# Two-layer trunk mixing retention, differential attention and a gated linear recurrence

A Trainium2 kernel in Tile, and a series of changes to it. Each change is traced through the code, then its result is given.

Each layer streams its weights through `wp` in chunks, splits them into a rounded float32r part and a residual, and runs projection passes of up to four PSUM banks in `run_pass`. Each bank is emptied by an `evac` function into tiles from the 77 `up` slots of [128, 512]. Normalisation, rotary tables, attention, the recurrence, retention and the gating are generators in the queue `side`; `pump` advances only its head, once after every second step of a pass. The per-token `rstd` is not applied to the activations `h` but to the projected results. Scheduler-tracked dependencies between reads and writes of a tile order the engines and DMAs, and tiles wait for slots in the order of their first writes.

## The inputs

The reference program's inputs, by name, type and shape:

~~~text
x: float32 [1, 512, 2048]
positions: int32 [1, 512]
pre_norm_g: float32 [2, 2048]
w_in: float32 [2, 2048, 6656]
diff_lambda_q1: float32 [2, 64]
diff_lambda_k1: float32 [2, 64]
diff_lambda_q2: float32 [2, 64]
diff_lambda_k2: float32 [2, 64]
diff_subln_g: float32 [2, 128]
lru_conv_w: float32 [2, 4, 768]
lru_conv_b: float32 [2, 768]
lru_wa: float32 [2, 8, 96, 96]
lru_ba: float32 [2, 768]
lru_wx: float32 [2, 8, 96, 96]
lru_bx: float32 [2, 768]
lru_lambda: float32 [2, 768]
w_out: float32 [2, 2048, 2048]
post_norm_g: float32 [2, 2048]
~~~

## The kernel

This version passes the check below.

~~~python
import math
from collections import deque
from itertools import chain
from contextlib import ExitStack
from fractions import Fraction
import numpy as np
import concourse.bass as bass
import concourse.tile as tile
from concourse import mybir
from concourse._compat import with_exitstack
F32 = mybir.dt.float32
F32R = mybir.dt.float32r
I32 = mybir.dt.int32
BF16 = mybir.dt.bfloat16
AF = mybir.ActivationFunctionType
ALU = mybir.AluOpType
AX = mybir.AxisListType
PSUM = bass.MemoryType.PSUM
DRAM = bass.MemoryType.DRAM
P = 128
DM = 2048
S = 512
DEPTH = 2
NK = DM // P
NT = S // P
D_MIX = 2048
RET_H = 6
DIFF_H = 4
LRU_W = 768
LRU_T = LRU_W // P
BW = 96
EPS = 1e-6
NU = 77
WBUFS = 3
NWARM = 9
NPOOL = 4
LEAD, SLEAD, RLEAD, NLEAD = 4, 8, 6, 2
DEFER = 3
HP = 300
XLEAD = {0: 0, 1: 1, 2: 2, 4: 3, 5: 4, 6: 5}
C_RQ, C_RV, C_RG, C_DQ, C_DK, C_DV, C_DG, C_LX = 0, 1536, 2304, 3072, 3584, 4096, 4608, 5120
PP_G, PP_CW, PP_CB, PP_BA, PP_BX, PP_LAM, PP_SUB, PP_SB, PP_N = 0, 16, 40, 46, 52, 58, 64, 65, 69
CP_INV, CP_SGN, CP_KW, CP_KD, CP_G1, CP_G2, CP_N = 0, 1, 2, 8, 14, 20, 26
CM_ID, CM_RET, CM_DIFF, CM_N = 0, 128, 256, 768
_INV_RET = [
    1065353216, 1063071321, 1061099790, 1059396409, 1057924709, 1056341746, 1054144565, 1052246229,
    1050606087, 1049189025, 1047353397, 1045237791, 1043409929, 1041830679, 1040466226, 1038387316,
    1036350251, 1034590252, 1033069632, 1031712886, 1029442674, 1027481237, 1025786578, 1024322413,
    1022704600, 1020518671, 1018630055, 1016998312, 1015588504, 1013719326, 1011614550, 1009796049,
    1008224885, 1006867417, 1004756202, 1002729568, 1000978578, 999465745, 998072996, 995814407,
    993863012, 992177030, 990720361, 989067887, 986893149, 985014201, 983390812, 981988222,
    980085658, 977991660, 976182470, 974619350, 973268833, 971125476, 969109218, 967367195,
    965862107, 964433539, 962186513, 960245111, 958567761, 957118550, 955431585, 953267991,
]
_INV_DIFF = [
    1065353216, 1061157137, 1058010522, 1054337179, 1050798235, 1047712803, 1043732615, 1040747895,
    1036831949, 1033475085, 1030116802, 1026341397, 1023510243, 1019364175, 1016180025, 1012562930,
    1008981770, 1005959600, 1001931932, 998911607, 995049016, 991652109, 988353832, 984533390,
    981668463, 977573004, 974350870, 970790693, 967166816, 964208661, 960132947, 957076594,
]
def _pieces(scale, bits, count):
    rest = Fraction(62831853071795864769252867665590057683943387987502, 10 ** 49) * scale
    unit = Fraction(2) ** int(rest).bit_length()
    out = []
    for _ in range(count):
        unit /= 2 ** bits
        q = rest // unit * unit
        rest -= q
        out.append(float(q))
    return out
class Pass:
    def __init__(self, form, wsrc, kts, banks, act, evac, defer=False):
        self.form, self.wsrc, self.kts = form, wsrc, kts
        self.banks, self.act, self.evac, self.defer = banks, act, evac, defer
@with_exitstack
def tile_hybrid_trunk(ctx, tc, x, xt, pos, ppar, lamqk, w_in, gw, w_out, postg, cp, cm, out):
    nc = tc.nc
    V, A, G, T = nc.vector, nc.scalar, nc.gpsimd, nc.tensor
    ctx.enter_context(tc.manual_schedule(engines={mybir.EngineType.SP}))
    const = ctx.enter_context(tc.tile_pool(name="const", bufs=1))
    up = ctx.enter_context(tc.tile_pool(name="up", bufs=NU))
    wp = ctx.enter_context(tc.tile_pool(name="wp", bufs=WBUFS))
    tp = ctx.enter_context(tc.tile_pool(name="tp", bufs=8))
    pb = ctx.enter_context(tc.tile_pool(name="pb", bufs=4, space=PSUM))
    pm = ctx.enter_context(tc.tile_pool(name="pm", bufs=3, space=PSUM))
    pa = ctx.enter_context(tc.tile_pool(name="pa", bufs=1, space=PSUM))
    dp = ctx.enter_context(tc.tile_pool(name="dp", bufs=1, space=DRAM))
    uid = [0]
    def nm(s):
        uid[0] += 1
        return f"{s}_{uid[0]}"
    def U(s, dt=F32):
        return up.tile([P, S], dt, tag="u", name=nm(s))
    def tiny(s, n):
        t = tp.tile([P, 32], F32, tag="tiny", name=nm(s))
        return t[:, :n]
    def SM(s):
        return pm.tile([P, S], F32, tag="sm", name=nm(s))
    x2 = x.rearrange("b s d -> (b s) d")
    out2 = out.rearrange("b s d -> (b s) d")
    xs = dp.tile([S, DM], F32, name="xs")
    cmt = const.tile([P, CM_N], F32, name="cmt")
    cpt = const.tile([P, CP_N], F32, name="cpt")
    ident = cmt[:, CM_ID:CM_ID + P]
    mret = cmt[:, CM_RET:CM_RET + P]
    pp = []
    for l in range(DEPTH):
        pp.append(const.tile([P, PP_N], F32, name=f"pp{l}"))
    nc.scalar.dma_start(pp[0], ppar[0])
    mhalf = const.tile([P, 8], F32, name="mhalf")
    G.memset(mhalf, -0.5)
    ones = const.tile([P, 1], F32, name="ones")
    G.memset(ones, 1.0)
    A.activation(ones, ones, AF.Identity)
    ones2 = const.tile([P, 1], F32, name="ones2")
    passes = []
    chunk_list = []
    chunk_tiles = {}
    loaded = [0]
    last_copy = [None]
    def load_chunk(i):
        p, c = chunk_list[i]
        raw = wp.tile([P, 2, S], F32, tag="raw", name=nm("raw"))
        hi = wp.tile([P, 2, S], F32R, tag="whi", name=nm("whi"))
        lo = wp.tile([P, 2, S], F32R, tag="wlo", name=nm("wlo"))
        src = p.wsrc[c].rearrange("p (k c) -> p k c", k=2)
        for a, b in (((0, 1), (1, 2)) if i == 0 else ((0, 2),)):
            if i == 0:
                load_xt(a)
            nc.sync.dma_start(raw[:, a:b, :], src[:, a:b, :])
            last_copy[0] = A.copy(hi[:, a:b, :], raw[:, a:b, :])
            V.tensor_tensor(lo[:, a:b, :], raw[:, a:b, :], hi[:, a:b, :], op=ALU.subtract)
        chunk_tiles[i] = (hi, lo)
    def ensure(i):
        while loaded[0] <= min(i, len(chunk_list) - 1):
            with tc.high_priority(HP):
                load_chunk(loaded[0])
            loaded[0] += 1
    side = deque()
    def pump(n=1):
        for _ in range(n):
            for g in list(side)[:1]:
                try:
                    next(g)
                except StopIteration:
                    side.remove(g)
    def drain():
        while side:
            pump()
    cbase = [0]
    def run_pass(p):
        nb = len(p.banks)
        ps = {b: pb.tile([P, S], F32, tag="big", name=nm("big")) for b in p.banks}
        nch = len(p.kts) // 2
        base = cbase[0]
        cbase[0] += nch
        cnt = {b: 0 for b in p.banks}
        total = len(p.kts) * 3
        def mm(c, b):
            hi, lo = chunk_tiles[base + c]
            for kk in range(2):
                ah, al = p.act[p.kts[2 * c + kk]]
                for wt, at in ((hi, ah), (hi, al), (lo, ah)):
                    if p.form == "A":
                        lhsT, rhs = wt[:, kk, b * P:(b + 1) * P], at
                    else:
                        lhsT, rhs = at[:, b * P:(b + 1) * P], wt[:, kk, :]
                    T.matmul(ps[b], lhsT=lhsT, rhs=rhs, start=(cnt[b] == 0), stop=(cnt[b] == total - 1))
                    cnt[b] += 1
            if cnt[b] == total:
                with tc.high_priority(HP):
                    p.evac(b, ps[b])
        order = []
        rest = 0
        if p.defer:
            order += [(c, b) for c in range(DEFER) for b in p.banks[:2]]
            order += [(c, b) for b in p.banks[2:] for c in range(DEFER)]
            rest = DEFER
        tail = nch - (2 if nb == 4 else 3)
        for c in range(rest, tail):
            order += [(c, b) for b in p.banks]
        for b in p.banks:
            order += [(c, b) for c in range(tail, nch)]
        for n, (c, b) in enumerate(order):
            ensure(base + max(c, n // nb) + 2)
            mm(c, b)
            if n % 2 == 1:
                pump()
        for c in range(nch):
            del chunk_tiles[base + c]
    cos_r = const.tile([P, S], F32, name="cos_r")
    sin_r = const.tile([P, S], F32, name="sin_r")
    cos_d = const.tile([P, S], F32, name="cos_d")
    sin_d = const.tile([P, S], F32, name="sin_d")
    magic = 12582912.0
    def tables():
        pi_ = U("posi", I32)
        nc.sync.dma_start(pi_, pos.rearrange("b s -> (b s)").partition_broadcast(P))
        nc.sync.dma_start(cpt, cp)
        nc.sync.dma_start(pp[1], ppar[1])
        r = U("ang")
        V.tensor_copy(r, pi_)
        V.tensor_scalar(r, r, cpt[:, CP_INV:CP_INV + 1], None, op0=ALU.mult)
        yield
        tau = 2.0 * math.pi
        def turns(src, unit):
            k = U("turn")
            V.tensor_scalar(k, src, 1.0 / unit, magic, op0=ALU.mult, op1=ALU.add)
            V.tensor_scalar(k, k, -magic, None, op0=ALU.add)
            return k
        def take(k, piece):
            V.scalar_tensor_tensor(r, k, -piece, r, op0=ALU.mult, op1=ALU.add)
        pA = _pieces(32768, 10, 6)
        pB = _pieces(1, 8, 6)
        pC = _pieces(1, 16, 3)
        k1 = turns(r, tau * 32768)
        take(k1, pA[0])
        take(k1, pA[1])
        yield
        k2 = turns(r, tau)
        take(k2, pB[0])
        take(k2, pB[1])
        take(k1, pA[2])
        yield
        k3 = turns(r, tau)
        take(k3, pC[0])
        take(k2, pB[2])
        take(k1, pA[3])
        yield
        k4 = turns(r, tau)
        take(k4, pC[0])
        take(k4, pC[1])
        take(k3, pC[1])
        yield
        for k, q in ((k2, pB[3]), (k1, pA[4]), (k2, pB[4]), (k1, pA[5]), (k2, pB[5]), (k3, pC[2]), (k4, pC[2])):
            take(k, q)
        lim = 3.1415925
        V.tensor_scalar(r, r, lim, -lim, op0=ALU.min, op1=ALU.max)
        yield
        rc = U("rc")
        V.scalar_tensor_tensor(rc, r, -1.0, r, op0=ALU.mult, op1=ALU.max)
        V.tensor_scalar(rc, rc, -1.0, math.pi / 2, op0=ALU.mult, op1=ALU.add)
        yield
        yield from lead(SLEAD)
        sg = cpt[64:128, CP_SGN:CP_SGN + 1]
        with tc.issue_after(last_copy[0].ins):
            A.activation(sin_r[0:64, :], r[0:64, :], AF.Sin)
            A.activation(sin_r[64:128, :], r[0:64, :], AF.Sin, scale=-1.0)
            A.activation(cos_r[0:64, :], rc[0:64, :], AF.Sin)
            A.activation(cos_r[64:128, :], rc[0:64, :], AF.Sin)
            A.activation(sin_d[0:64, :], r[64:128, :], AF.Sin, scale=sg)
            A.activation(sin_d[64:128, :], r[64:128, :], AF.Sin, scale=sg)
            A.activation(cos_d[0:64, :], rc[64:128, :], AF.Sin)
            A.activation(cos_d[64:128, :], rc[64:128, :], AF.Sin)
        yield
    ssx = const.tile([P, NT, 4], F32, name="ssx")
    ssy = const.tile([P, NT, 4], F32, name="ssy")
    msy = const.tile([P, NT], F32, name="msy")
    rstd = const.tile([P, NT], F32, name="rstd")
    junk = const.tile([P, S], F32, name="junk")
    lamneg = const.tile([P, DEPTH], F32, name="lamneg")
    lruc = const.tile([P, DEPTH, LRU_T], F32, name="lruc")
    subg = const.tile([P, DEPTH], F32, name="subg")
    def rsqrt_mean(dst, src, n, w):
        t = tiny("ms", w)
        V.tensor_scalar(t, src, 1.0 / n, EPS, op0=ALU.mult, op1=ALU.add)
        G.tensor_tensor(dst, t, mhalf[:, :w], op=ALU.pow)
    def layer_params(l):
        lam_init = 0.8 - 0.6 * math.exp(-0.3 * l)
        lq = U("lq")
        nc.sync.dma_start(lq[:, :256], lamqk[l].partition_broadcast(P))
        d = tiny("dots", 2)
        for j in range(2):
            V.tensor_tensor(lq[:, 256 + 64 * j:320 + 64 * j], lq[:, 128 * j:128 * j + 64],
                            lq[:, 128 * j + 64:128 * j + 128], op=ALU.mult)
            V.tensor_reduce(d[:, j:j + 1], lq[:, 256 + 64 * j:320 + 64 * j], op=ALU.add, axis=AX.X)
        yield
        two = tiny("two", 8)
        V.memset(two, 2.0)
        log2e = 1.4426950408889634
        V.tensor_scalar(d, d, log2e, None, op0=ALU.mult)
        e = tiny("e", 2)
        G.tensor_tensor(e, two[:, :2], d, op=ALU.pow)
        yield
        V.tensor_tensor(lamneg[:, l:l + 1], e[:, 1:2], e[:, 0:1], op=ALU.subtract)
        V.tensor_scalar(lamneg[:, l:l + 1], lamneg[:, l:l + 1], -lam_init, None, op0=ALU.add)
        V.tensor_scalar(subg[:, l:l + 1], pp[l][:, PP_SUB:PP_SUB + 1], 1.0 - lam_init, None, op0=ALU.mult)
        lam = pp[l][:, PP_LAM:PP_LAM + LRU_T]
        na = tiny("na", LRU_T)
        V.tensor_scalar(na, lam, -1.0, None, op0=ALU.mult)
        V.tensor_tensor(na, na, lam, op=ALU.min)
        V.tensor_scalar(na, na, log2e, None, op0=ALU.mult)
        u = tiny("u", LRU_T)
        G.tensor_tensor(u, two[:, :LRU_T], na, op=ALU.pow)
        yield
        den = tiny("den", LRU_T)
        V.tensor_scalar(den, u, 2.0, None, op0=ALU.add)
        V.reciprocal(den, den)
        V.tensor_tensor(u, u, den, op=ALU.mult)
        s2 = tiny("s2", LRU_T)
        V.tensor_tensor(s2, u, u, op=ALU.mult)
        acc = tiny("acc", LRU_T)
        V.tensor_scalar(acc, s2, 1.0 / 19, 1.0 / 17, op0=ALU.mult, op1=ALU.add)
        for n in (15, 13, 11, 9, 7, 5, 3, 1):
            V.tensor_tensor(acc, acc, s2, op=ALU.mult)
            V.tensor_scalar(acc, acc, 1.0 / n, None, op0=ALU.add)
        V.tensor_tensor(acc, acc, u, op=ALU.mult)
        mn = tiny("mn", LRU_T)
        V.tensor_scalar(mn, lam, 0.0, None, op0=ALU.min)
        V.scalar_tensor_tensor(acc, acc, -2.0, mn, op0=ALU.mult, op1=ALU.add)
        V.tensor_scalar(lruc[:, l, :], acc, 8.0, None, op0=ALU.mult)
        yield
    def layer_rstd(st):
        ss = tiny("ss", NT)
        V.tensor_reduce(ss, ssx, op=ALU.add, axis=AX.X)
        rsqrt_mean(rstd, ss, DM, NT)
        yield
        ps = SM("rsb")
        for tb in range(NT):
            rb = tp.tile([P, P], F32, tag="rb", name=nm("rb"), bufs=2)
            V.tensor_copy(rb, rstd[:, tb:tb + 1].to_broadcast([P, P]))
            T.transpose(ps[:, tb * P:(tb + 1) * P], rb, ident)
        st["rsb"] = U("rsb")
        V.tensor_copy(st["rsb"], ps)
        yield
    prepared = [False]
    def lead(n):
        for _ in range(n):
            yield
    def ready():
        prepared[0] = True
        yield
    def wait_ready():
        while not prepared[0]:
            yield
    def scale_tables(st):
        yield from wait_ready()
        for name, table in (("cos_d", cos_d), ("sin_d", sin_d), ("cos_r", cos_r), ("sin_r", sin_r)):
            st[name] = U(name)
            V.tensor_tensor(st[name], table, st["rsb"], op=ALU.mult)
            if name[0] == "s":
                yield
        st["turned"] = 0
    def rope(st, raw, dst, key, kind):
        while st["turned"] is None:
            yield
        t2 = U("rt2")
        if kind == "ret":
            cos, sin = st["cos_r"], st["sin_r"]
            swaps, w = ((0, 64), (64, 0)), 64
        else:
            cos, sin = st["cos_d"], st["sin_d"]
            swaps, w = ((0, 32), (32, 0), (64, 96), (96, 64)), 32
        for a, b in swaps:
            V.tensor_tensor(t2[b:b + w, :], raw[a:a + w, :], sin[a:a + w, :], op=ALU.mult)
            if w == 32 and a == 32:
                yield
        V.tensor_tensor(raw, raw, cos, op=ALU.mult)
        V.tensor_tensor(raw, raw, t2, op=ALU.add)
        st["turned"] += 1
        if st["turned"] == 8:
            del st["cos_d"], st["sin_d"]
        elif st["turned"] == 20:
            del st["cos_r"], st["sin_r"]
        if kind == "ret":
            dst[key] = raw
        yield
        if kind != "ret":
            yield from stack(st, raw, key, kind)
    def stack(st, nat, h, kind):
        lo_, hi_ = slice(0, 64), slice(64, 128)
        s0, s1 = U("st", F32R), U("st", F32R)
        if kind == "dq":
            A.copy(s0[lo_, :], nat[lo_, :])
            A.copy(s1[hi_, :], nat[hi_, :])
            V.tensor_tensor(s0[hi_, :], nat[lo_, :], s0[lo_, :], op=ALU.subtract)
            V.tensor_tensor(s1[lo_, :], nat[hi_, :], s1[hi_, :], op=ALU.subtract)
            st["dqs"][h] = (s0, s1)
        else:
            A.copy(s0[lo_, :], nat[lo_, :])
            A.copy(s1[hi_, :], nat[hi_, :])
            A.copy(s0[hi_, :], nat[lo_, :])
            A.copy(s1[lo_, :], nat[hi_, :])
            k0, k1 = U("kl", F32R), U("kl", F32R)
            G.memset(k0[hi_, :].bitcast(F32), 0.0)
            G.memset(k1[lo_, :].bitcast(F32), 0.0)
            V.tensor_tensor(k0[lo_, :], nat[lo_, :], s0[lo_, :], op=ALU.subtract)
            V.tensor_tensor(k1[hi_, :], nat[hi_, :], s1[hi_, :], op=ALU.subtract)
            st["dks"][h] = (s0, s1, k0, k1)
        yield
    def evac_rope(st, ps, dst, key, kind):
        raw = U("qk")
        A.copy(raw, ps)
        side.append(rope(st, raw, dst, key, kind))
    def diff_attention(l, st):
        dv = st["dv"]
        st["dod"] = {}
        units = [(i, h) for i in range(NT) for h in range(DIFF_H)]
        s0s, s1s, wts, accs, pws = {}, {}, {}, {}, {}
        def stage_a(i, h):
            n = (i + 1) * P
            if h == 0:
                s0s[i] = tiny("s0", 4)
                s1s[i] = tiny("s1", 4)
            mx = tiny("mx", 2)
            prob = []
            sc = []
            for c in range(2):
                ps = SM("sc")
                sc.append(ps)
                blk = slice(i * P, (i + 1) * P)
                qs, ks, kl = st["dqs"][h][c], st["dks"][h][c], st["dks"][h][2 + c]
                T.matmul(ps[:, :n], lhsT=qs[:, blk], rhs=ks[:, :n], start=True, stop=False)
                T.matmul(ps[:, :n], lhsT=qs[:, blk], rhs=kl[:, :n], start=False, stop=True)
            for c in range(2):
                V.tensor_tensor_reduce(out=sc[c][:, :n], in0=sc[c][:, :n],
                                       in1=cmt[:, CM_DIFF + S - n:CM_DIFF + S], scale=1.0, scalar=-3e38,
                                       op0=ALU.add, op1=ALU.max, accum_out=mx[:, c:c + 1])
            V.tensor_scalar(mx, mx, -0.125, None, op0=ALU.mult)
            for c, sums in ((0, s0s[i]), (1, s1s[i])):
                p = U("pr")
                A.activation(p[:, :n], sc[c][:, :n], AF.Exp, bias=mx[:, c:c + 1], scale=0.125,
                             accum_out=sums[:, h:h + 1])
                prob.append(p)
            cc = tiny("cc", 1)
            V.reciprocal(cc, s1s[i][:, h:h + 1])
            V.scalar_tensor_tensor(cc, cc, lamneg[:, l:l + 1], s0s[i][:, h:h + 1], op0=ALU.mult, op1=ALU.mult)
            V.scalar_tensor_tensor(prob[0][:, :n], prob[1][:, :n], cc, prob[0][:, :n], op0=ALU.mult, op1=ALU.add)
            pws[i, h] = prob[0]
        def stage_b(i, h):
            n = (i + 1) * P
            w = pws.pop((i, h))
            ps = SM("wT")
            for kb in range(i + 1):
                T.transpose(ps[:, kb * P:(kb + 1) * P], w[:, kb * P:(kb + 1) * P], ident)
            wt = U("wT")
            A.copy(wt[:, :n], ps[:, :n])
            wts[i, h] = wt
        def stage_c(i, h):
            if h == 0:
                accs[i] = pa.tile([P, S], F32, tag="acc", name=nm("acc"))
            wt = wts.pop((i, h))
            for kb in range(i + 1):
                T.matmul(accs[i][:, h * P:(h + 1) * P], lhsT=wt[:, kb * P:(kb + 1) * P],
                         rhs=dv[kb][:, h * P:(h + 1) * P], start=(kb == 0), stop=(kb == i))
            if h == DIFF_H - 1:
                o = U("dod")
                V.tensor_copy(o, accs[i])
                sq = U("dsq")
                A.activation(sq, accs[i], AF.Square)
                ss = tiny("dss", 4)
                V.tensor_reduce(ss, sq.rearrange("p (h e) -> p h e", h=DIFF_H), op=ALU.add, axis=AX.X)
                r0 = tiny("r0", 4)
                V.reciprocal(r0, s0s[i])
                V.tensor_tensor(ss, ss, r0, op=ALU.mult)
                V.tensor_tensor(ss, ss, r0, op=ALU.mult)
                f = tiny("df", 4)
                rsqrt_mean(f, ss, P, 4)
                V.tensor_tensor(f, f, r0, op=ALU.mult)
                o3 = o.rearrange("p (h e) -> p h e", h=DIFF_H)
                V.tensor_tensor(o3, o3, f[:, :, None].to_broadcast([P, DIFF_H, P]), op=ALU.mult)
                st["dod"][i] = o
        A.activation(ones2, ones, AF.Exp)
        yield
        for n in range(len(units) + 2):
            if n < len(units):
                stage_a(*units[n])
            if 0 <= n - 1 < len(units):
                stage_b(*units[n - 1])
            if 0 <= n - 2 < len(units):
                stage_c(*units[n - 2])
            yield
            if n < 4 or units[min(n, 15)][0] >= 2:
                yield
    def evac_dv(st):
        def f(tb, ps):
            t = U("dv")
            A.activation(t, ps, AF.Identity, scale=rstd[:, tb:tb + 1])
            st["dv"][tb] = t
        return f
    def silu_gate(ps, tb, width, name):
        s = U(name)
        A.activation(s[:, :width], ps, AF.Sigmoid, scale=rstd[:, tb:tb + 1])
        return s
    def evac_dg(st):
        def f(tb, ps):
            s = silu_gate(ps, tb, S, "dgs")
            V.scalar_tensor_tensor(s, ps, rstd[:, tb:tb + 1], s, op0=ALU.mult, op1=ALU.mult)
            st["dg"][tb] = s
        return f
    def diff_final(l, st):
        for tb in range(NT):
            V.tensor_tensor(st["dod"][tb], st["dod"][tb], st["dg"][tb], op=ALU.mult)
        yield
        for h in range(DIFF_H):
            ps = SM("dT")
            for tb in range(NT):
                T.transpose(ps[:, tb * P:(tb + 1) * P], st["dod"][tb][:, h * P:(h + 1) * P], ident)
            hi, lo = U("mhi", F32R), U("mlo", F32R)
            A.activation(hi, ps, AF.Identity, scale=subg[:, l:l + 1])
            V.scalar_tensor_tensor(lo, ps, subg[:, l:l + 1], hi, op0=ALU.mult, op1=ALU.subtract)
            st["mix"][6 + h] = (hi, lo)
            yield
    def lru_half(l, st, hf):
        pr = pp[l]
        wts = []
        for g in range(2):
            raw, hi, lo = U("gwr"), U("gwh", F32R), U("gwl", F32R)
            nw = 4 * BW
            nc.sync.dma_start(raw[:BW, :nw], gw[l, hf, g])
            A.copy(hi[:BW, :nw], raw[:BW, :nw])
            V.tensor_tensor(lo[:BW, :nw], raw[:BW, :nw], hi[:BW, :nw], op=ALU.subtract)
            wts.append((hi, lo))
        yield
        xc, xh, xl = [], [], []
        x4h, x4l = U("x4h", F32R), U("x4l", F32R)
        for j in range(3):
            t = 3 * hf + j
            lx = st["lx"][t]
            cw = [pr[:, PP_CW + 4 * t + q:PP_CW + 4 * t + q + 1] for q in range(4)]
            c = U("xc")
            V.tensor_scalar(c, lx, cw[3], pr[:, PP_CB + t:PP_CB + t + 1], op0=ALU.mult, op1=ALU.add)
            for q in (2, 1, 0):
                d = 3 - q
                V.scalar_tensor_tensor(c[:, d:], lx[:, :S - d], cw[q], c[:, d:], op0=ALU.mult, op1=ALU.add)
            h = U("xh", F32R)
            A.copy(h, c)
            A.copy(x4h[32 * j:32 * j + 32, :], c[BW:P, :])
            lo = U("xl", F32R)
            V.tensor_tensor(lo[:BW, :], c[:BW, :], h[:BW, :], op=ALU.subtract)
            V.tensor_tensor(x4l[32 * j:32 * j + 32, :], c[BW:P, :], h[BW:P, :], op=ALU.subtract)
            xc.append(c), xh.append(h), xl.append(lo)
            yield
        xh.append(x4h), xl.append(x4l)
        gates = [[U("gt") for _ in range(3)] for _ in range(2)]
        for g in range(2):
            wh, wl = wts[g]
            for b in range(4):
                ps = SM("gate")
                cols = slice(b * BW, (b + 1) * BW)
                for n, (wt, at) in enumerate(((wh, xh[b]), (wh, xl[b]), (wl, xh[b]))):
                    T.matmul(ps[:BW, :], lhsT=wt[:BW, cols], rhs=at[:BW, :], start=(n == 0), stop=(n == 2))
                if b < 3:
                    bcol = (PP_BA, PP_BX)[g] + 3 * hf + b
                    A.activation(gates[g][b][:BW, :], ps[:BW, :], AF.Sigmoid, bias=pr[:BW, bcol:bcol + 1])
                else:
                    bcol = PP_SB + 2 * g + hf
                    for j in range(3):
                        A.activation(gates[g][j][BW:P, :], ps[32 * j:32 * j + 32, :], AF.Sigmoid,
                                     bias=pr[32 * j:32 * j + 32, bcol:bcol + 1])
                yield
        for j in range(3):
            G.tensor_tensor(gates[1][j], gates[1][j], xc[j], op=ALU.mult)
        nms, as_ = [], []
        for j in range(3):
            t = 3 * hf + j
            c = lruc[:, l, t:t + 1]
            a = U("la")
            A.activation(a, gates[0][j], AF.Exp, scale=c)
            th = U("lt")
            A.activation(th, gates[0][j], AF.Tanh, scale=c)
            a2 = gates[0][j]
            G.tensor_tensor(a2, a, a, op=ALU.mult)
            V.scalar_tensor_tensor(a2, a2, 1.0, th, op0=ALU.add, op1=ALU.mult)
            nms.append(a2), as_.append(a)
            yield
        for j in range(3):
            t = 3 * hf + j
            A.activation(nms[j], nms[j], AF.Sqrt, scale=-1.0)
            V.tensor_tensor(nms[j], nms[j], gates[1][j], op=ALU.mult)
            h = U("lh")
            V.tensor_tensor_scan(h, as_[j], nms[j], 0.0, op0=ALU.mult, op1=ALU.add)
            st["lh"][t] = h
            yield
    def evac_lx(st, ps, t):
        o = U("lx")
        V.tensor_tensor(o, ps, st["rsb"], op=ALU.mult)
        st["lx"][t] = o
    def evac_lg(st, ps, t):
        o = U("lg")
        V.tensor_tensor(o, ps, st["rsb"], op=ALU.mult)
        s = U("lgs")
        A.activation(s, o, AF.Sigmoid)
        G.tensor_tensor(s, s, o, op=ALU.mult)
        st["lg"][t] = s
    def lru_final(st):
        for t in range(LRU_T):
            m = st["lh"][t]
            V.tensor_tensor(m, m, st["lg"][t], op=ALU.mult)
            hi, lo = U("mhi", F32R), U("mlo", F32R)
            A.copy(hi, m)
            V.tensor_tensor(lo, m, hi, op=ALU.subtract)
            st["mix"][10 + t] = (hi, lo)
            yield
    def ret_head(l, st, h):
        q, k, v = st["rq"][h], st["rk"][h], st["rv"][h]
        ps = SM("rs")
        for n in range(NT):
            T.matmul(ps[:, n * P:(n + 1) * P], lhsT=k[:, n * P:(n + 1) * P], rhs=q[:, n * P:(n + 1) * P],
                     start=True, stop=True)
        pk = SM("rk")
        for n in range(NT - 1):
            T.transpose(pk[:, n * P:(n + 1) * P], k[:, n * P:(n + 1) * P], ident)
        sT = U("sT")
        V.scalar_tensor_tensor(sT.rearrange("p (n i) -> p n i", n=NT), ps.rearrange("p (n i) -> p n i", n=NT),
                               cpt[:, CP_KW + h:CP_KW + h + 1], mret[:, None, :].to_broadcast([P, NT, P]),
                               op0=ALU.mult, op1=ALU.mult)
        kn = U("kn")
        A.activation(kn[:, :384], pk[:, :384], AF.Identity, scale=cpt[:, CP_KD + h:CP_KD + h + 1])
        yield
        pv = SM("kv")
        for n in range(NT - 1):
            T.matmul(pv[:, n * P:(n + 1) * P], lhsT=kn[:, n * P:(n + 1) * P], rhs=v[:, n * P:(n + 1) * P],
                     start=True, stop=True)
        dec = math.exp(P * math.log1p(-(2.0 ** (-5 - h))))
        sst = U("rst")
        V.tensor_copy(sst[:, :P], pv[:, :P])
        for n in (1, 2):
            V.scalar_tensor_tensor(sst[:, n * P:(n + 1) * P], sst[:, (n - 1) * P:n * P], dec,
                                   pv[:, n * P:(n + 1) * P], op0=ALU.mult, op1=ALU.add)
        yield
        po = SM("ro")
        for n in range(NT):
            T.matmul(po[:, n * P:(n + 1) * P], lhsT=sT[:, n * P:(n + 1) * P], rhs=v[:, n * P:(n + 1) * P],
                     start=True, stop=(n == 0))
            if n:
                T.matmul(po[:, n * P:(n + 1) * P], lhsT=q[:, n * P:(n + 1) * P],
                         rhs=sst[:, (n - 1) * P:n * P], start=False, stop=True)
        sq = U("rsq")
        A.activation(sq, po, AF.Square)
        ss = tiny("rss", 4)
        V.tensor_reduce(ss, sq.rearrange("p (n e) -> p n e", n=NT), op=ALU.add, axis=AX.X)
        V.tensor_scalar(ss, ss, cpt[:, CP_G2 + h:CP_G2 + h + 1], EPS, op0=ALU.mult, op1=ALU.add)
        f = tiny("rf", 4)
        G.tensor_tensor(f, ss, mhalf[:, :4], op=ALU.pow)
        V.tensor_scalar(f, f, cpt[:, CP_G1 + h:CP_G1 + h + 1], None, op0=ALU.mult)
        o = U("ro")
        V.tensor_tensor(o.rearrange("p (n e) -> p n e", n=NT), po.rearrange("p (n e) -> p n e", n=NT),
                        f[:, :, None].to_broadcast([P, NT, P]), op=ALU.mult)
        st["ro"][h] = o
        del st["rq"][h], st["rk"][h], st["rv"][h]
        yield
    def ret_all(l, st, heads):
        for h in heads:
            yield from ret_head(l, st, h)
    def ret_final(st, heads):
        for h in heads:
            o = st["ro"].pop(h)
            G.tensor_tensor(o, o, st["rg"][h], op=ALU.mult)
            ps = SM("rT")
            for tb in range(NT):
                T.transpose(ps[:, tb * P:(tb + 1) * P], o[:, tb * P:(tb + 1) * P], ident)
            hi, lo = U("mhi", F32R), U("mlo", F32R)
            A.copy(hi, ps)
            V.tensor_tensor(lo, ps, hi, op=ALU.subtract)
            st["mix"][h] = (hi, lo)
            yield
    def evac_rvg(st, items):
        def f(tb, ps):
            gl = [j for j, (kind, h) in enumerate(items) if kind == "g"]
            if gl:
                g0, g1 = gl[0] * P, (gl[-1] + 1) * P
                s = silu_gate(ps[:, g0:g1], tb, g1 - g0, "rgs")
            for j, (kind, h) in enumerate(items):
                d = st["rv" if kind == "v" else "rg"]
                if h not in d:
                    d[h] = U("r" + kind)
                dst = d[h][:, tb * P:(tb + 1) * P]
                src = ps[:, j * P:(j + 1) * P]
                if kind == "v":
                    if j % 2:
                        A.activation(dst, src, AF.Identity, scale=rstd[:, tb:tb + 1])
                    else:
                        V.tensor_scalar(dst, src, rstd[:, tb:tb + 1], None, op0=ALU.mult)
                else:
                    V.scalar_tensor_tensor(dst, src, rstd[:, tb:tb + 1], s[:, j * P - g0:(j + 1) * P - g0],
                                           op0=ALU.mult, op1=ALU.mult)
        return f
    def load_x(l, st):
        src = x2 if l == 0 else xs
        for tb in range(NT):
            for n in range(4):
                t = U("xr")
                nc.sync.dma_start(t, src[tb * P:(tb + 1) * P, n * S:(n + 1) * S])
                st["xr"][tb, n] = t
                if n % 2:
                    yield
    def squares(st, tbs):
        for t in tbs:
            for q in range(4):
                A.activation(junk, st["y"][t, q], AF.Square, accum_out=ssx[:, t, q:q + 1])
                if q % 2:
                    yield
    def evac_y(l, st, n):
        def f(tb, ps):
            y = U("y")
            A.activation(junk, ps, AF.Square, accum_out=ssy[:, tb, n:n + 1])
            st["y"][tb, n] = y
            if n == 3:
                ms = tiny("sy", 1)
                V.scalar_tensor_tensor(ms, ssy[:, tb, 3:4], 1.0 / DM, msy[:, tb:tb + 1], op0=ALU.mult, op1=ALU.add)
                st["ry"][tb] = tiny("ry", 1)
                G.tensor_tensor(st["ry"][tb], ms, mhalf[:, :1], op=ALU.pow)
            V.tensor_tensor(y, ps, st["pg"][n], op=ALU.mult)
            if n == 2:
                ss = tiny("sy", 1)
                V.tensor_reduce(ss, ssy[:, tb, :3], op=ALU.add, axis=AX.X)
                V.tensor_scalar(msy[:, tb:tb + 1], ss, 1.0 / DM, EPS, op0=ALU.mult, op1=ALU.add)
            if n == 3 and l == DEPTH - 1:
                for q in range(4):
                    finish(l, st, tb, q)
            elif n == 3:
                if tb % 2:
                    for q in range(4):
                        for t in (tb - 1, tb):
                            finish(l, st, t, q)
                    side.append(squares(st, (tb - 1, tb)))
        return f
    def finish(l, st, tb, n):
        last = l == DEPTH - 1
        rs, y, xr = st["ry"][tb], st["y"][tb, n], st["xr"].pop((tb, n))
        if last and n == 3:
            A.activation(y, y, AF.Identity, scale=rs)
            G.tensor_tensor(y, y, xr, op=ALU.add)
        else:
            V.scalar_tensor_tensor(y, y, rs, xr, op0=ALU.mult, op1=ALU.add)
        dst = out2 if last else xs
        eng = nc.sync if last and tb >= 2 else nc.gpsimd
        eng.dma_start(dst[tb * P:(tb + 1) * P, n * S:(n + 1) * S], y)
        if not last:
            hn = st["next"]["h"]
            ps = SM("hT")
            for j in range(4):
                T.transpose(ps[:, j * P:(j + 1) * P], y[:, j * P:(j + 1) * P], ident)
            for j in range(4):
                k = 4 * n + j
                if k not in hn:
                    hn[k] = (U("hhi", F32R), U("hlo", F32R))
                hi, lo = (t[:, tb * P:(tb + 1) * P] for t in hn[k])
                g = pp[l + 1][:, PP_G + k:PP_G + k + 1]
                A.activation(hi, ps[:, j * P:(j + 1) * P], AF.Identity, scale=g)
                V.scalar_tensor_tensor(lo, ps[:, j * P:(j + 1) * P], g, hi, op0=ALU.mult, op1=ALU.subtract)
    def new_state():
        return {k: {} for k in ("h", "dq", "dk", "dqs", "dks", "dv", "dg", "lx", "lg", "lh", "rq", "rk", "rv", "rg", "ro",
                                "mix", "y", "ry", "xr", "pg")} | {"turned": None}
    states = [new_state() for _ in range(DEPTH)]
    for l in range(DEPTH - 1):
        states[l]["next"] = states[l + 1]
    allk = list(range(NK))
    outk = list(range(10, 16)) + list(range(0, 10))
    layer_passes = []
    for l in range(DEPTH):
        st = states[l]
        W = w_in[l]
        tbs = list(range(NT))
        def A_(c0, evac):
            return Pass("A", W[c0 // S], allk, tbs, st["h"], evac)
        def B_(c0, evac, defer=False):
            return Pass("B", W[c0 // S], allk, tbs, st["h"], evac, defer)
        def ev_rq(st, base):
            def f(b, ps):
                i = base + b
                evac_rope(st, ps, st["rq"] if i < 6 else st["rk"], i % 6, "ret")
            return f
        def ev_l(st, base):
            def f(b, ps):
                i = base + b
                if i < 6:
                    evac_lx(st, ps, i)
                else:
                    evac_lg(st, ps, i - 6)
            return f
        seq = [
            (B_(C_DV, evac_dv(st), l > 0), []),
            (A_(C_DQ, lambda b, ps, st=st: evac_rope(st, ps, st["dq"], b, "dq")), []),
            (A_(C_DK, lambda b, ps, st=st: evac_rope(st, ps, st["dk"], b, "dk")),
             [lambda st=st, l=l: diff_attention(l, st)]),
            (A_(C_LX, ev_l(st, 0)), [lambda st=st, l=l: lru_half(l, st, 0)]),
            (A_(C_LX + 512, ev_l(st, 4)), [lambda st=st, l=l: lru_half(l, st, 1)]),
            (A_(C_LX + 1024, ev_l(st, 8)), [lambda st=st: lru_final(st)]),
            (A_(C_RQ, ev_rq(st, 0)), []),
            (A_(C_RQ + 512, ev_rq(st, 4)), []),
            (A_(C_RQ + 1024, ev_rq(st, 8)), []),
            (B_(C_RV, evac_rvg(st, [("v", 0), ("v", 1), ("v", 2), ("v", 3)])),
             [lambda st=st, l=l: ret_all(l, st, range(4))]),
            (B_(C_RV + 512, evac_rvg(st, [("v", 4), ("v", 5), ("g", 0), ("g", 1)])),
             [lambda st=st, l=l: ret_all(l, st, (4, 5))]),
            (B_(C_RV + 1024, evac_rvg(st, [("g", 2), ("g", 3), ("g", 4), ("g", 5)])),
             [lambda st=st: ret_final(st, range(6))]),
            (B_(C_DG, evac_dg(st)), [lambda st=st, l=l: diff_final(l, st)]),
        ]
        WO = w_out[l]
        for n in range(4):
            groups = [tbs] if n < 3 else [[0, 1], [2, 3]]
            for g in groups:
                seq.append((Pass("B", WO[n], outk, g, st["mix"], evac_y(l, st, n)), []))
        layer_passes.append(seq)
        for p, _ in seq:
            passes.append(p)
            for c in range(len(p.kts) // 2):
                chunk_list.append((p, c))
    st = states[0]
    xts = {}
    def load_xt(k):
        xts[k] = U("xT")
        nc.sync.dma_start(xts[k], xt[k * P:(k + 1) * P, :])
    def start_h(k):
        hi, lo = U("hhi", F32R), U("hlo", F32R)
        g = pp[0][:, PP_G + k:PP_G + k + 1]
        A.activation(hi, xts[k], AF.Identity, scale=g)
        V.scalar_tensor_tensor(lo, xts[k], g, hi, op0=ALU.mult, op1=ALU.subtract)
        st["h"][k] = (hi, lo)
    def start_norm():
        nc.sync.dma_start(cmt, cm)
        acc = {}
        for k in range(NK):
            j = int(k % NPOOL == 1)
            sq = U("xsq")
            with tc.high_priority(HP):
                A.activation(sq, xts[k], AF.Square)
                if j in acc:
                    (V, G)[j].tensor_tensor(acc[j], acc[j], sq, op=ALU.add)
                else:
                    acc[j] = sq
            if k % 2:
                yield
        yield from lead(NLEAD)
        ps = SM("ssx")
        for tb in range(NT):
            for j in range(2):
                T.matmul(ps[:, tb:tb + 1], lhsT=acc[j][:, tb * P:(tb + 1) * P], rhs=ones,
                         start=(j == 0), stop=(j == 1))
        V.tensor_copy(ssx[:, :, 0], ps[:, :NT])
        V.memset(ssx[:, :, 1:], 0.0)
        yield from layer_rstd(st)
    warm = const.tile([P, S], BF16, name="warm")
    G.memset(warm, 0.0)
    wps = SM("warm")
    for n in range(NWARM):
        T.matmul(wps, lhsT=warm[:, :P], rhs=warm, start=(n == 0), stop=(n == NWARM - 1))
    V.tensor_copy(junk[:, :1], wps[:, :1])
    for k in range(NK):
        if k % 2 == 0 and k // 2 in XLEAD:
            ensure(XLEAD[k // 2])
        if k > 1:
            load_xt(k)
        start_h(k)
    for l in range(DEPTH):
        st = states[l]
        if l == 0:
            side.append(chain(start_norm(), lead(LEAD), tables(), layer_params(0), layer_params(1), ready(), scale_tables(st)))
        else:
            side.append(chain(lead(RLEAD), layer_rstd(st), scale_tables(st)))
        for i, (p, tasks) in enumerate(layer_passes[l]):
            if i == 13:
                drain()
            if i in (13, 14, 15, 16):
                n = i - 13
                st["pg"][n] = U("pg")
                nc.sync.dma_start(st["pg"][n], postg[l, n * S:(n + 1) * S].partition_broadcast(P))
            if i == 15:
                side.append(load_x(l, st))
            run_pass(p)
            for t in tasks:
                side.append(t())
def _constants():
    f32 = np.float32
    idx = np.arange(P, dtype=np.float64)
    lg = np.log1p(-np.power(2.0, -5.0 - np.arange(RET_H)))
    cp = np.zeros((P, CP_N), f32)
    cp[:64, CP_INV] = np.array(_INV_RET, np.uint32).view(f32)
    cp[64:96, CP_INV] = np.array(_INV_DIFF, np.uint32).view(f32)
    cp[96:128, CP_INV] = np.array(_INV_DIFF, np.uint32).view(f32)
    cp[:, CP_SGN] = np.where(np.arange(P) >= 96, -1.0, 1.0)
    sc = P ** -0.5
    cp[:, CP_KW:CP_KW + 6] = np.exp(-(idx[:, None] + 1.0) * lg[None, :]) * sc
    cp[:, CP_KD:CP_KD + 6] = np.exp((P - 1.0 - idx[:, None]) * lg[None, :]) * sc
    cp[:, CP_G1:CP_G1 + 6] = np.exp((idx[:, None] + 1.0) * lg[None, :])
    cp[:, CP_G2:CP_G2 + 6] = np.exp(2.0 * (idx[:, None] + 1.0) * lg[None, :]) / P
    cm = np.zeros((P, CM_N), f32)
    cm[:, CM_ID:CM_ID + P] = np.eye(P)
    i = np.arange(P)
    cm[:, CM_RET:CM_RET + P] = (i[None, :] >= i[:, None])
    cm[:, CM_DIFF + 384:CM_DIFF + 512] = np.where(i[None, :] <= i[:, None], 0.0, -1e30)
    return cp, cm
def _lru_order():
    order = []
    for hf in range(2):
        for j in range(3):
            order += range((4 * hf + j) * BW, (4 * hf + j + 1) * BW)
            order += range((4 * hf + 3) * BW + 32 * j, (4 * hf + 3) * BW + 32 * j + 32)
    return np.array(order)
def _param_block(inp, lru):
    f32 = np.float32
    pp = np.zeros((DEPTH, P, PP_N), f32)
    pp[:, :, PP_G:PP_G + NK] = np.asarray(inp["pre_norm_g"]).reshape(DEPTH, NK, P).transpose(0, 2, 1)
    cw = np.asarray(inp["lru_conv_w"])[:, :, lru].reshape(DEPTH, 4, LRU_T, P)
    pp[:, :, PP_CW:PP_CW + 24] = cw.transpose(0, 3, 2, 1).reshape(DEPTH, P, 24)
    for col, name in ((PP_CB, "lru_conv_b"), (PP_BA, "lru_ba"), (PP_BX, "lru_bx"), (PP_LAM, "lru_lambda")):
        v = np.asarray(inp[name])[:, lru]
        pp[:, :, col:col + LRU_T] = v.reshape(DEPTH, LRU_T, P).transpose(0, 2, 1)
    pp[:, :, PP_SUB] = np.asarray(inp["diff_subln_g"])
    for g, name in enumerate(("lru_ba", "lru_bx")):
        for hf in range(2):
            pp[:, :BW, PP_SB + 2 * g + hf] = np.asarray(inp[name])[:, (4 * hf + 3) * BW:(4 * hf + 4) * BW]
    return pp
def _gate_blocks(inp):
    w = np.stack([np.asarray(inp["lru_wa"]), np.asarray(inp["lru_wx"])], axis=1)
    w = w.reshape(DEPTH, 2, 2, 4, BW, BW)
    return w.transpose(0, 2, 1, 4, 3, 5).reshape(DEPTH, 2, 2, BW, 4 * BW)
def _chunks(w):
    d, r, c = w.shape
    w = w.reshape(d, r // (2 * P), 2, P, c // S, S)
    return w.transpose(0, 4, 1, 3, 2, 5).reshape(d, c // S, r // (2 * P), P, 2 * S)
def kernel(**inputs):
    import concourse.bacc as _bacc
    from concourse.bass_utils import run_bass_kernel_spmd as _run
    cp, cm = _constants()
    lru = _lru_order()
    x = np.asarray(inputs["x"])
    w_in, w_out = np.asarray(inputs["w_in"]), np.asarray(inputs["w_out"])
    cols = np.concatenate([np.arange(C_LX), C_LX + lru, C_LX + LRU_W + lru])
    rows = np.concatenate([D_MIX - LRU_W + lru, np.arange(D_MIX - LRU_W)])
    lam = np.concatenate([np.asarray(inputs[f"diff_lambda_{n}"]) for n in ("q1", "k1", "q2", "k2")], axis=1)
    arrays = {
        "in_x": x,
        "in_xt": x[0].T,
        "in_pos": np.asarray(inputs["positions"]),
        "in_ppar": _param_block(inputs, lru),
        "in_lamqk": lam,
        "in_w_in": _chunks(w_in[:, :, cols]),
        "in_gw": _gate_blocks(inputs),
        "in_w_out": _chunks(w_out[:, rows, :]),
        "in_postg": np.asarray(inputs["post_norm_g"]),
        "in_cp": cp,
        "in_cm": cm,
    }
    arrays = {k: np.ascontiguousarray(v) for k, v in arrays.items()}
    nc = _bacc.Bacc("TRN2", target_bir_lowering=False, num_devices=1)
    args = [nc.dram_tensor(k, v.shape, mybir.dt.from_np(v.dtype), kind="ExternalInput").ap()
            for k, v in arrays.items()]
    args.append(nc.dram_tensor("out_0", (1, S, DM), F32, kind="ExternalOutput").ap())
    with tile.TileContext(nc) as tc:
        tile_hybrid_trunk(tc, *args)
    r = _run(nc, [arrays], core_ids=[0])
    return r.results[0]["out_0"]
~~~

## The check

Each version is built for the chip and then run in the instruction-level simulator with its race detector on. The run must end, and the outputs must be finite and agree with the reference within bounds. A version can fail by a data race (a PSUM bank conflict among them), a semaphore race, a deadlock, NaN or inf, wrong values, a read of memory that it has not written, or a refusal by the build. The simulator fills memory that was never written with NaN and refuses most reads of bytes that still belong to an earlier tile. Tile gives a tile its slot at its first write; tiles of one tag take their slots in the order in which the code first writes them, while other ready work may be reordered; a deadlock over slots is found when the kernel is built.

## Change 1, to the kernel above

~~~diff
--- before.py
+++ after.py
@@ -550,7 +550,7 @@
                                      bias=pr[32 * j:32 * j + 32, bcol:bcol + 1])
                 yield
         for j in range(3):
-            G.tensor_tensor(gates[1][j], gates[1][j], xc[j], op=ALU.mult)
+            V.tensor_tensor(gates[1][j], gates[1][j], xc[j], op=ALU.mult)
         nms, as_ = [], []
         for j in range(3):
             t = 3 * hf + j
@@ -560,7 +560,7 @@
             th = U("lt")
             A.activation(th, gates[0][j], AF.Tanh, scale=c)
             a2 = gates[0][j]
-            G.tensor_tensor(a2, a, a, op=ALU.mult)
+            V.tensor_tensor(a2, a, a, op=ALU.mult)
             V.scalar_tensor_tensor(a2, a2, 1.0, th, op0=ALU.add, op1=ALU.mult)
             nms.append(a2), as_.append(a)
             yield
@@ -646,7 +646,7 @@
     def ret_final(st, heads):
         for h in heads:
             o = st["ro"].pop(h)
-            G.tensor_tensor(o, o, st["rg"][h], op=ALU.mult)
+            V.tensor_tensor(o, o, st["rg"][h], op=ALU.mult)
             ps = SM("rT")
             for tb in range(NT):
                 T.transpose(ps[:, tb * P:(tb + 1) * P], o[:, tb * P:(tb + 1) * P], ident)
@@ -719,11 +719,7 @@
     def finish(l, st, tb, n):
         last = l == DEPTH - 1
         rs, y, xr = st["ry"][tb], st["y"][tb, n], st["xr"].pop((tb, n))
-        if last and n == 3:
-            A.activation(y, y, AF.Identity, scale=rs)
-            G.tensor_tensor(y, y, xr, op=ALU.add)
-        else:
-            V.scalar_tensor_tensor(y, y, rs, xr, op0=ALU.mult, op1=ALU.add)
+        V.scalar_tensor_tensor(y, y, rs, xr, op0=ALU.mult, op1=ALU.add)
         dst = out2 if last else xs
         eng = nc.sync if last and tb >= 2 else nc.gpsimd
         eng.dma_start(dst[tb * P:(tb + 1) * P, n * S:(n + 1) * S], y)
~~~

The change moves the multiplies in `lru_half` and `ret_final` from GpSimd to the Vector engine, and makes `finish` use one fused Vector instruction for every quarter of `y`. Two things are to be checked: whether `gates[0][j]` is overwritten as `a2` only after the `Exp` and `Tanh` activations have read it, and whether `finish` reads completed `rs`, `y` and `xr` before its DMA stores `y`.

`gates[0][j]` holds a Sigmoid result. `Exp` into `a` and `Tanh` into `th` read it on the Scalar engine, and the multiply that rewrites it as `a2` stands below both. Read and write dependencies are tracked per tile whichever engine runs, so the Vector multiply waits for both activations. The next `V.scalar_tensor_tensor(a2, a2, 1.0, th, ...)` now shares its producer's engine. The Trainium skill's page "VectorE: DVE Perf Modes" says the drain alone does not make such a read safe; the tracked edge on `a2` supplies the wait.

At `n == 3`, `evac_y` writes `st["ry"][tb]`, then `y`, then calls `finish` (in layer 0 at odd `tb`, for two blocks); quarters 0 to 2 were written in three earlier passes. `load_x` is queued at `i == 15` and needs nine pumps of that pass's 16, so all 16 `xr` tiles exist. The fused instruction computes `y * rs + xr`, and the store reads `y` behind it.

No changed line allocates a tile or makes a tile's first write, so the slot order of `up` is untouched.

Verdict: it passes the check.

Result: the version passed the check.

## Change 2, to the kernel above

~~~diff
--- before.py
+++ after.py
@@ -390,7 +390,7 @@
         yield
     def evac_rope(st, ps, dst, key, kind):
         raw = U("qk")
-        A.copy(raw, ps)
+        V.tensor_tensor(raw, ps, st["rsb"], op=ALU.mult)
         side.append(rope(st, raw, dst, key, kind))
     def diff_attention(l, st):
         dv = st["dv"]
~~~

The change makes `evac_rope` multiply the PSUM result by `st["rsb"]` on the Vector engine where it was copied by the Scalar engine. Two things are to be checked: whether the per-token `rstd` factor enters each query and key exactly once between `evac_rope` and the tables that `rope` reads, and whether `st["rsb"]` is set and written before the first `evac_rope` of each layer uses it.

`scale_tables` already multiplies `cos_d`, `sin_d`, `cos_r` and `sin_r` by `st["rsb"]`, and `rope` uses those products, so each query and key now carries `rstd` squared. That is a value fault, but slots are settled at build, before any value exists. `st["rsb"]` itself is in time: in both layers `layer_rstd` writes it at pump 12 of 16 in the `C_DV` pass, one pass before the first `evac_rope`.

What changes is its lifetime, which now runs to the `C_RQ + 1024` pass. In layer 0, at the last `evac_lg`, `up` holds 32 `h` tiles, 4 `dv`, `cos_r` and `sin_r`, 24 stacked tiles, 6 `lx`, 5 `lgs`, 2 `dod`, the new `lg` and `rsb`: 77.

The sixth `lgs` finds no slot. The three `sm` slots hold two `sc` and one `wT`, whose readers write `pr` and `wT` tiles of `u` that come after this `lgs`. The stacked tiles are released only by scores of row block 3, which need `sm`. `rsb` waits for evacuations writing later `qk` tiles. The circle is closed.

Verdict: it deadlocks.

Result: the version deadlocked.

~~~text
DeadlockException: Deadlock detected!
Tile lgs_448_2421 (needed by I-2422, InstActivation from kernel.py::583) is waiting for a slot of tag 'u' of pool 'up' (bufs=77); all of that tag's slots are held by cos_r_196_1135, dod_373_2108, dod_420_2300, dv_109_514, dv_110_528, dv_111_542, dv_112_556, hhi_15_146, hhi_18_152, hhi_24_164, hhi_27_170, hhi_30_176, hhi_33_182, hhi_39_194, hhi_42_200, hhi_48_212, hhi_51_218, hhi_57_230, hhi_60_236, hhi_63_242, hhi_66_248, hhi_7_130, hhi_9_134, hlo_10_135, hlo_16_147, hlo_19_153, hlo_25_165, hlo_28_171, hlo_31_177, hlo_34_183, hlo_40_195, hlo_43_201, hlo_49_213, hlo_52_219, hlo_58_231, hlo_61_2 [cut]
Tile sc_467_2488 (needed by I-2489, InstMatmult from kernel.py::413) is waiting for a slot of tag 'sm' of pool 'pm' (bufs=3); all of that tag's slots are held by sc_450_2425, sc_451_2428, wT_455_2442.
[cut]
~~~

## Change 3, to the kernel above

~~~diff
--- before.py
+++ after.py
@@ -34,7 +34,7 @@
 WBUFS = 3
 NWARM = 9
 NPOOL = 4
-LEAD, SLEAD, RLEAD, NLEAD = 4, 8, 6, 2
+LEAD, SLEAD, RLEAD = 4, 8, 6
 DEFER = 3
 HP = 300
 XLEAD = {0: 0, 1: 1, 2: 2, 4: 3, 5: 4, 6: 5}
@@ -112,7 +112,6 @@
     ones = const.tile([P, 1], F32, name="ones")
     G.memset(ones, 1.0)
     A.activation(ones, ones, AF.Identity)
-    ones2 = const.tile([P, 1], F32, name="ones2")
     passes = []
     chunk_list = []
     chunk_tiles = {}
@@ -333,35 +332,18 @@
     def wait_ready():
         while not prepared[0]:
             yield
-    def scale_tables(st):
+    def rope(st, raw, dst, key, kind):
         yield from wait_ready()
-        for name, table in (("cos_d", cos_d), ("sin_d", sin_d), ("cos_r", cos_r), ("sin_r", sin_r)):
-            st[name] = U(name)
-            V.tensor_tensor(st[name], table, st["rsb"], op=ALU.mult)
-            if name[0] == "s":
-                yield
-        st["turned"] = 0
-    def rope(st, raw, dst, key, kind):
-        while st["turned"] is None:
-            yield
         t2 = U("rt2")
         if kind == "ret":
-            cos, sin = st["cos_r"], st["sin_r"]
-            swaps, w = ((0, 64), (64, 0)), 64
+            V.tensor_tensor(t2[64:128, :], raw[0:64, :], sin_r[0:64, :], op=ALU.mult)
+            V.tensor_tensor(t2[0:64, :], raw[64:128, :], sin_r[64:128, :], op=ALU.mult)
+            G.tensor_tensor(raw, raw, cos_r, op=ALU.mult)
         else:
-            cos, sin = st["cos_d"], st["sin_d"]
-            swaps, w = ((0, 32), (32, 0), (64, 96), (96, 64)), 32
-        for a, b in swaps:
-            V.tensor_tensor(t2[b:b + w, :], raw[a:a + w, :], sin[a:a + w, :], op=ALU.mult)
-            if w == 32 and a == 32:
-                yield
-        V.tensor_tensor(raw, raw, cos, op=ALU.mult)
-        V.tensor_tensor(raw, raw, t2, op=ALU.add)
-        st["turned"] += 1
-        if st["turned"] == 8:
-            del st["cos_d"], st["sin_d"]
-        elif st["turned"] == 20:
-            del st["cos_r"], st["sin_r"]
+            for a, b in ((0, 32), (32, 0), (64, 96), (96, 64)):
+                V.tensor_tensor(t2[b:b + 32, :], raw[a:a + 32, :], sin_d[a:a + 32, :], op=ALU.mult)
+            G.tensor_tensor(raw, raw, cos_d, op=ALU.mult)
+        (G if kind == 'ret' else V).tensor_tensor(raw, raw, t2, op=ALU.add)
         if kind == "ret":
             dst[key] = raw
         yield
@@ -379,8 +361,8 @@
         else:
             A.copy(s0[lo_, :], nat[lo_, :])
             A.copy(s1[hi_, :], nat[hi_, :])
-            A.copy(s0[hi_, :], nat[lo_, :])
-            A.copy(s1[lo_, :], nat[hi_, :])
+            G.tensor_scalar(s0[hi_, :], nat[lo_, :], 1.0, 0.0, op0=ALU.mult, op1=ALU.add)
+            G.tensor_scalar(s1[lo_, :], nat[hi_, :], 1.0, 0.0, op0=ALU.mult, op1=ALU.add)
             k0, k1 = U("kl", F32R), U("kl", F32R)
             G.memset(k0[hi_, :].bitcast(F32), 0.0)
             G.memset(k1[lo_, :].bitcast(F32), 0.0)
@@ -390,7 +372,7 @@
         yield
     def evac_rope(st, ps, dst, key, kind):
         raw = U("qk")
-        A.copy(raw, ps)
+        V.tensor_tensor(raw, ps, st["rsb"], op=ALU.mult)
         side.append(rope(st, raw, dst, key, kind))
     def diff_attention(l, st):
         dv = st["dv"]
@@ -460,8 +442,6 @@
                 o3 = o.rearrange("p (h e) -> p h e", h=DIFF_H)
                 V.tensor_tensor(o3, o3, f[:, :, None].to_broadcast([P, DIFF_H, P]), op=ALU.mult)
                 st["dod"][i] = o
-        A.activation(ones2, ones, AF.Exp)
-        yield
         for n in range(len(units) + 2):
             if n < len(units):
                 stage_a(*units[n])
@@ -470,7 +450,7 @@
             if 0 <= n - 2 < len(units):
                 stage_c(*units[n - 2])
             yield
-            if n < 4 or units[min(n, 15)][0] >= 2:
+            if units[min(n, 15)][0] >= 2:
                 yield
     def evac_dv(st):
         def f(tb, ps):
@@ -742,7 +722,7 @@
                 V.scalar_tensor_tensor(lo, ps[:, j * P:(j + 1) * P], g, hi, op0=ALU.mult, op1=ALU.subtract)
     def new_state():
         return {k: {} for k in ("h", "dq", "dk", "dqs", "dks", "dv", "dg", "lx", "lg", "lh", "rq", "rk", "rv", "rg", "ro",
-                                "mix", "y", "ry", "xr", "pg")} | {"turned": None}
+                                "mix", "y", "ry", "xr", "pg")}
     states = [new_state() for _ in range(DEPTH)]
     for l in range(DEPTH - 1):
         states[l]["next"] = states[l + 1]
@@ -816,15 +796,13 @@
         for k in range(NK):
             j = int(k % NPOOL == 1)
             sq = U("xsq")
-            with tc.high_priority(HP):
-                A.activation(sq, xts[k], AF.Square)
-                if j in acc:
-                    (V, G)[j].tensor_tensor(acc[j], acc[j], sq, op=ALU.add)
-                else:
-                    acc[j] = sq
+            A.activation(sq, xts[k], AF.Square)
+            if j in acc:
+                (V, G)[j].tensor_tensor(acc[j], acc[j], sq, op=ALU.add)
+            else:
+                acc[j] = sq
             if k % 2:
                 yield
-        yield from lead(NLEAD)
         ps = SM("ssx")
         for tb in range(NT):
             for j in range(2):
@@ -848,9 +826,9 @@
     for l in range(DEPTH):
         st = states[l]
         if l == 0:
-            side.append(chain(start_norm(), lead(LEAD), tables(), layer_params(0), layer_params(1), ready(), scale_tables(st)))
+            side.append(chain(start_norm(), lead(LEAD), tables(), layer_params(0), layer_params(1), ready()))
         else:
-            side.append(chain(lead(RLEAD), layer_rstd(st), scale_tables(st)))
+            side.append(chain(lead(RLEAD), layer_rstd(st)))
         for i, (p, tasks) in enumerate(layer_passes[l]):
             if i == 13:
                 drain()
~~~

The change drops `scale_tables`, applies `st["rsb"]` in `evac_rope`, lets `rope` read the shared tables, moves some work to GpSimd, and alters yields and priorities. Two things are to be checked: whether `st["rsb"]` and `rstd` are written in program order before the first evacuation using them, and whether the GpSimd writes to `s0[hi_, :]` and `s1[lo_, :]` match the rounded halves that `stack` needs.

`run_pass` evacuates bank 0 of the `C_DV` pass after 12 pumps. Layer 0's `start_norm` now yields eight times before `layer_rstd`, so `rstd` is written at pump 9 and `rsb` at pump 10. In layer 1 four pumps finish `squares` and six are `lead(RLEAD)`; `rstd` falls at 11 and `rsb` at 12. Both precede every use. The tables are shared constants without `rstd`, so `evac_rope` applies the factor exactly once.

`s0[hi_, :]` must hold the float32r rounding of `nat[lo_, :]`. The Trainium skill's page "GPSIMD Engine Reference" puts ordinary elementwise work in fp32; times 1.0 plus 0.0 keeps the value, and the F32R tile sets the rounding, as for `A.copy`. These rows meet only the query residual in `dqs`; the key residual comes from `s0[lo_, :]`. `s1[lo_, :]` mirrors this.

`rsb` lives three passes longer, but the scaled `cos_r` and `sin_r` no longer occupy `up`. Before row block 3, layer 0 holds 32 `h`, 4 `dv`, 1 `rsb`, 24 stacked, 6 `lx`, 2 `lgs`, 2 `dod`: 71. Attention adds at most five, within 77.

Verdict: it passes the check.

Result: the version passed the check.

## Change 4, to the kernel above

~~~diff
--- before.py
+++ after.py
@@ -579,14 +579,19 @@
     def evac_lg(st, ps, t):
         o = U("lg")
         V.tensor_tensor(o, ps, st["rsb"], op=ALU.mult)
-        s = U("lgs")
-        A.activation(s, o, AF.Sigmoid)
-        G.tensor_tensor(s, s, o, op=ALU.mult)
-        st["lg"][t] = s
+        st["lg"][t] = o
     def lru_final(st):
+        gate = {}
+        def silu(t):
+            gate[t] = U("lgs")
+            A.activation(gate[t], st["lg"][t], AF.Sigmoid)
+            V.tensor_tensor(gate[t], gate[t], st["lg"].pop(t), op=ALU.mult)
+        silu(0)
         for t in range(LRU_T):
+            if t + 1 < LRU_T:
+                silu(t + 1)
             m = st["lh"][t]
-            V.tensor_tensor(m, m, st["lg"][t], op=ALU.mult)
+            V.tensor_tensor(m, m, gate.pop(t), op=ALU.mult)
             hi, lo = U("mhi", F32R), U("mlo", F32R)
             A.copy(hi, m)
             V.tensor_tensor(lo, m, hi, op=ALU.subtract)
@@ -719,11 +724,7 @@
     def finish(l, st, tb, n):
         last = l == DEPTH - 1
         rs, y, xr = st["ry"][tb], st["y"][tb, n], st["xr"].pop((tb, n))
-        if last and n == 3:
-            A.activation(y, y, AF.Identity, scale=rs)
-            G.tensor_tensor(y, y, xr, op=ALU.add)
-        else:
-            V.scalar_tensor_tensor(y, y, rs, xr, op0=ALU.mult, op1=ALU.add)
+        V.scalar_tensor_tensor(y, y, rs, xr, op0=ALU.mult, op1=ALU.add)
         dst = out2 if last else xs
         eng = nc.sync if last and tb >= 2 else nc.gpsimd
         eng.dma_start(dst[tb * P:(tb + 1) * P, n * S:(n + 1) * S], y)
~~~

The change moves the SiLU of the LRU gate from `evac_lg` into `lru_final`, one tile ahead of its use, and makes `finish` always use the fused Vector instruction. Two things are to be checked: whether the `NU` slots of `up` suffice with `lg` tiles held until `lru_final` and `lgs` written there, and whether every `st["lg"][t]` and `gate[t]` is filled before it is popped.

At layer 0's last `evac_lg`, `up` holds 32 `h`, 4 `dv`, `cos_r`, `sin_r`, `rsb`, 24 stacked tiles, 6 `lx`, 5 `lg` and 2 `dod`: 76. The earlier unit's `pr` and `wT` go back through transposes and matmuls needing no `u` slot. The sixth `lg` is tile 77, and writing it is the last read of `rsb`: 76 again. The first `pr` of unit (2, 3) takes that slot and empties an `sc`. Scores of unit (3, 0) take the `sm` slot, and their matmuls last read three stacked tiles, so the second `pr` fits.

When `lru_final` starts in layer 0, 32 `h`, 4 `dod`, 6 `lh`, 6 `lg`, 12 `qk` and 2 tables make 62. Each turn trades `lh` and `lg` for `mhi` and `mlo`; two gates and a fresh pair give at most 66.

`evac_lg` fills `st["lg"]` 0 and 1 in the `C_LX + 512` pass and 2 to 5 in the next, after which `lru_final` is queued. `silu(0)` and `silu(t + 1)` create each gate before its single pop. `finish` keeps the sum `y * rs + xr`.

Verdict: it passes the check.

Result: the version passed the check.

## Change 5, on top of change 4

~~~diff
--- before.py
+++ after.py
@@ -550,7 +550,7 @@
                                      bias=pr[32 * j:32 * j + 32, bcol:bcol + 1])
                 yield
         for j in range(3):
-            G.tensor_tensor(gates[1][j], gates[1][j], xc[j], op=ALU.mult)
+            V.tensor_tensor(gates[1][j], gates[1][j], xc[j], op=ALU.mult)
         nms, as_ = [], []
         for j in range(3):
             t = 3 * hf + j
@@ -560,7 +560,7 @@
             th = U("lt")
             A.activation(th, gates[0][j], AF.Tanh, scale=c)
             a2 = gates[0][j]
-            G.tensor_tensor(a2, a, a, op=ALU.mult)
+            V.tensor_tensor(a2, a, a, op=ALU.mult)
             V.scalar_tensor_tensor(a2, a2, 1.0, th, op0=ALU.add, op1=ALU.mult)
             nms.append(a2), as_.append(a)
             yield
@@ -783,9 +783,9 @@
             (A_(C_RQ + 512, ev_rq(st, 4)), []),
             (A_(C_RQ + 1024, ev_rq(st, 8)), []),
             (B_(C_RV, evac_rvg(st, [("v", 0), ("v", 1), ("v", 2), ("v", 3)])),
-             [lambda st=st, l=l: ret_all(l, st, range(4))]),
+             []),
             (B_(C_RV + 512, evac_rvg(st, [("v", 4), ("v", 5), ("g", 0), ("g", 1)])),
-             [lambda st=st, l=l: ret_all(l, st, (4, 5))]),
+             [lambda st=st, l=l: ret_all(l, st, range(6))]),
             (B_(C_RV + 1024, evac_rvg(st, [("g", 2), ("g", 3), ("g", 4), ("g", 5)])),
              [lambda st=st: ret_final(st, range(6))]),
             (B_(C_DG, evac_dg(st)), [lambda st=st, l=l: diff_final(l, st)]),
~~~

The change moves two multiplies in `lru_half` to the Vector engine and starts all six heads of `ret_all` after the second `C_RV` pass. Two things are to be checked: whether the `NU` slots of `up` hold the longer-lived `rq`, `rk` and `rv` tiles beside later passes' tiles without a circular wait, and whether `ret_final` finds `st["ro"][h]` and `st["rg"][h]` filled for every head.

`pump` serves only the head of `side`. In layer 0 the twelve `ret` ropes end at pump 3 of the `C_RV + 1024` pass, so heads 0 to 3 cannot start earlier under either placement. In layer 1 the ropes end at pump 3 of `C_RV + 512`, and the heads now wait for that pass to finish. There `up` holds 32 `h`, 4 `dod`, 12 `mix` tiles, 12 `rq` and `rk`, 6 `rv` and 2 `rg`: 68. A head adds at most `sT`, `kn`, `rst`, `rsq` and `ro`, reaching 73 of 77, then releases three inputs and keeps one output. By layer 1's next evacuation, after 12 pumps, four heads are done. In layer 0 the ropes' two tables and one `rt2` make 71. No waiting tile is needed to free another.

`evac_rvg` writes `rg` 0 and 1 in `C_RV + 512` and 2 to 5 in `C_RV + 1024`. `ret_final` is queued after that pass, behind `ret_all`, whose `range(6)` fills every `st["ro"][h]`.

The two Vector multiplies in `lru_half` rewrite tiles already written, so they alter no slot order.

Verdict: it passes the check.

Result: the version passed the check.

## Change 6, on top of change 1

~~~diff
--- before.py
+++ after.py
@@ -462,15 +462,15 @@
                 st["dod"][i] = o
         A.activation(ones2, ones, AF.Exp)
         yield
-        for n in range(len(units) + 2):
+        for n in range(len(units) + 3):
+            if 0 <= n - 2 < len(units):
+                stage_b(*units[n - 2])
+            if 0 <= n - 3 < len(units):
+                stage_c(*units[n - 3])
             if n < len(units):
                 stage_a(*units[n])
-            if 0 <= n - 1 < len(units):
-                stage_b(*units[n - 1])
-            if 0 <= n - 2 < len(units):
-                stage_c(*units[n - 2])
             yield
-            if n < 4 or units[min(n, 15)][0] >= 2:
+            if n < len(units) and (n < 4 or units[n][0] >= 2):
                 yield
     def evac_dv(st):
         def f(tb, ps):
@@ -560,7 +560,7 @@
             th = U("lt")
             A.activation(th, gates[0][j], AF.Tanh, scale=c)
             a2 = gates[0][j]
-            V.tensor_tensor(a2, a, a, op=ALU.mult)
+            G.tensor_tensor(a2, a, a, op=ALU.mult)
             V.scalar_tensor_tensor(a2, a2, 1.0, th, op0=ALU.add, op1=ALU.mult)
             nms.append(a2), as_.append(a)
             yield
@@ -646,7 +646,7 @@
     def ret_final(st, heads):
         for h in heads:
             o = st["ro"].pop(h)
-            V.tensor_tensor(o, o, st["rg"][h], op=ALU.mult)
+            G.tensor_tensor(o, o, st["rg"][h], op=ALU.mult)
             ps = SM("rT")
             for tb in range(NT):
                 T.transpose(ps[:, tb * P:(tb + 1) * P], o[:, tb * P:(tb + 1) * P], ident)
~~~

The change runs `stage_b` two and `stage_c` three iterations behind `stage_a`, issues them before it, alters the yields, and returns two multiplies to GpSimd. Two things are to be checked: whether the eight `tiny` slots and the `sm` and `u` slots cover all tiles live across the longer pipeline, and whether every unit's `pws` and `wts` entries are set before being popped, through the last unit.

`tiny` stays within eight: `s0` and `s1` of two row blocks overlap briefly with four norm tiles, and `s1` of the older block is already free. `u` and `sm` are tighter. In layer 0's `C_LX + 1024` pass, iteration 10 runs before `evac_lg` of tile 4. `up` then holds 32 `h`, 4 `dv`, `cos_r`, `sin_r`, `rsb`, 24 stacked tiles, 6 `lx`, 4 `lgs`, the new `lg` and 2 `dod`: 76. The 77th is `prob[0]` of `units[10]`, which `stage_b` now reads in iteration 12.

Tile 4's `lgs` therefore waits. To free that `prob[0]`, iteration 12 needs an `sm` slot for its `wT`. The three are held by iteration 11's `wT` of `units[9]` and two `sc` of `units[11]`. Emptying them writes a `wT` and two `pr` in `u`, all later than the waiting `lgs`. The stacked tiles need scores of row block 3, also behind `sm`. The circle is closed.

The entries themselves are sound: n reaches 18, and each `pws` and `wts` entry is set one or two iterations before its pop. The build stops over slots.

Verdict: it deadlocks.

Result: the version deadlocked.

~~~text
DeadlockException: Deadlock detected!
Tile whi_473_2506 (needed by I-2509, InstTensorCopy from kernel.py::131) is waiting for a slot of tag 'whi' of pool 'wp' (bufs=3); all of that tag's slots are held by whi_419_2293, whi_422_2305, whi_460_2447.
Tile raw_512_2696 (needed by I-2699, InstDMACopy from kernel.py::130) is waiting for a slot of tag 'raw' of pool 'wp' (bufs=3); all of that tag's slots are held by raw_472_2505, raw_483_2562, raw_500_2636.
Tile wT_462_2476 (needed by I-2477, InstMatmult from kernel.py::435) is waiting for a slot of tag 'sm' of pool 'pm' (bufs=3); all of that tag's slots are held by sc_450_2425, sc_451_2428, wT_446_2414.
[cut]
~~~
